# A change to a kernel

A Trainium2 kernel in raw Bass. Each change is traced through the code before it is run; then its result is given, and at the end why.

## The inputs

From the reference program:

~~~python
D_MODEL = 1024
BATCH = 1
SEQ = 256
DEPTH = 2
GRID_W = 64
CTX_LEN = 256
A_WIDTH = D_MODEL // 4
A_GROUPS = 4
A_GDIM = A_WIDTH // A_GROUPS
CHUNK = 128
B_HEAD_DIM = 64
B_HEADS = (D_MODEL // 2) // B_HEAD_DIM
B_KV_HEADS = B_HEADS // 4
B_WIDTH = B_HEADS * B_HEAD_DIM
WINDOW = 128
BLOCK = 128
C_V_DIM = 64
C_QK_DIM = C_V_DIM // 2
C_HEADS = (D_MODEL // 4) // C_V_DIM
C_WIDTH = C_HEADS * C_V_DIM
Q_BLOCK = 128
MIX_WIDTH = A_WIDTH + B_WIDTH + C_WIDTH
PROJ_SIZES = (2 * A_WIDTH, B_WIDTH, B_KV_HEADS * B_HEAD_DIM, B_KV_HEADS * B_HEAD_DIM,
              C_HEADS * 2 * C_QK_DIM, C_HEADS * 2 * C_QK_DIM, C_WIDTH)
PROJ_WIDTH = sum(PROJ_SIZES)
D_FF = 256 * ((8 * D_MODEL // 3 + 255) // 256)
CONV_W = 3
ROPE_BASE = 10000.0
EPS = 1e-6
N_MIXERS = 2
N_HEADS = 8
KV_HEADS = 2
GROUP = N_HEADS // KV_HEADS
HEAD_DIM = D_MODEL // N_HEADS
Q_DIM = N_HEADS * HEAD_DIM
KV_DIM = KV_HEADS * HEAD_DIM
AXIS_DIM = HEAD_DIM // 2
AXIS_PAIRS = AXIS_DIM // 2
D_FF_2 = 2816
def setup_inputs(seed=0):
    out = dict(first_inputs(seed))
    for name, value in second_inputs(seed + 1).items():
        if name != "x":
            out[name + "_2"] = value
    return out
def setup_inputs(seed=0):
    import zlib
    import numpy as np
    out = dict(_drawn_inputs(seed))
    spreads = {}
    factors = {'b_ada': 3.798,
     'norm1_g': 8.0,
     'norm2_g': 8.0,
     'a_bs': 8.0,
     'b_qnorm': 8.0,
     'b_knorm': 8.0,
     'b_sink': 8.0,
     'c_qnorm': 8.0,
     'c_knorm': 8.0,
     'c_lam': 8.0,
     'c_subln': 56.928,
     'conv_b': 8.0,
     'g_pre_mix_2': 3.428,
     'g_post_mix_2': 21.528,
     'g_post_ffn_2': 23.712,
     'g_q_2': 21.843,
     'g_k_2': 23.475,
     'b_pool_2': 64.0,
     'pool_scale_2': 29.264,
     'conv_b_2': 28.447,
     'b_mod_2': 3.312,
     'g_pre_ffn_2': 7.162}
    for name, (base, spread) in spreads.items():
        noise = np.random.default_rng([zlib.crc32(name.encode()), seed]).standard_normal(out[name].shape)
        drawn = base * np.exp(spread * noise) if base else spread * noise
        out[name] = __import__('jax').numpy.asarray(drawn.astype(out[name].dtype))
    for name, factor in factors.items():
        out[name] = (out[name] * factor).astype(out[name].dtype)
    return out
~~~

## The kernel

This version passes the check below. Parts that the changes do not touch are left out, as marked.

~~~python
import math
from contextlib import ExitStack
import numpy as np
import concourse.bass as bass
from concourse import mybir
F32, F32R, BF16 = mybir.dt.float32, mybir.dt.float32r, mybir.dt.bfloat16
ALU = mybir.AluOpType
ACT = mybir.ActivationFunctionType
AX = mybir.AxisListType
P = 128
D = 1024
KT = D // P
SEQ = 256
# ... lines 14 to 16 left out
NLAYER = 4
IS_L = [True, True, False, False]
TN = [512, 512, 512, 256]
TT = [512, 256, 256, 256]
LAM_INIT = [0.8 - 0.6 * math.exp(-0.3 * i) for i in range(2)]
NEG = -float(2 ** 100)
NPROJ = [16, 16, 12, 4]
NOUT = [8, 8, 8, 0]
NUP = 2 * FT
DOWN_KT = [6, 5, 6, 5]
NDOWN = 4 * KT
LAYER_BLOCKS = [NPROJ[l] + NOUT[l] + NUP + NDOWN for l in range(NLAYER)]
BASE = [sum(LAYER_BLOCKS[:l]) for l in range(NLAYER + 1)]
# ... lines 30 to 33 left out
LAYER_TILES = [TPROJ[l] + NOUT[l] + NUP + KT for l in range(NLAYER)]
TBASE = [sum(LAYER_TILES[:l]) for l in range(NLAYER + 1)]
# ... lines 36 to 43 left out
ROUNDS = [(0, "n1"), (0, "n2"), (1, "n1"), (1, "n2"), (2, "n1"), (2, "p1"), (2, "n2"), (2, "p2"),
          (3, "n1"), (3, "p1"), (3, "n2"), (3, "p2")]
ROUND = {k: i for i, k in enumerate(ROUNDS)}
# ... lines 47 to 58 left out
POST = {k: i for i, k in enumerate([r for r in ROUNDS if r[1][0] == "p"])}
# ... lines 60 to 74 left out
LT = {"c64": 0, "s64": 256, "c32": 512, "s32": 768, "perm64": 1024, "perm32": 1152, "mask0": 1280, "mask1": 1408}
# ... lines 76 to 88 left out
    col, at = {}, 0
# ... lines 90 to 98 left out
def build(nc, A):
    ctx = ExitStack()
    with ctx:
        origin = (nc.sbuf_base + 31) // 32 * 32
        top = [origin]
        def sb(name, shape, dt=F32, at=None):
            size = 4
            for s in shape[1:]:
                size *= s
            if dt == BF16:
                size //= 2
            if at is None:
                at = top[0]
                top[0] += (size + 31) // 32 * 32
            return nc.alloc_sbuf_tensor_at(name, shape, dt, offset=at)
        X = sb("X", [P, KT, 512])
        hhat = top[0]
        HH = sb("HH", [P, KT, 512], F32R)
        HL = sb("HL", [P, KT, 512], F32R)
# ... lines 118 to 124 left out
        SQ = sb("SQ", [P, 2, 512], at=yat)
        NT = sb("NT", [P, 2, 512], at=yat + 4096)
        ACC = sb("ACC", [P, 512], at=yat + 4096)
        NORM = {512: sb("NORM512", [P, 4, 512], at=yat), 256: sb("NORM256", [P, 4, 256], at=yat + 4096)}
# ... lines 129 to 133 left out
        DER = sb("DER", [P, 4, KT, 2])
# ... lines 135 to 139 left out
        w0 = top[0]
# ... lines 141 to 144 left out
        GW = {"A": GWA, "B": sb("GWB", [P, 4, 512], at=w0 + 69632)}
# ... lines 146 to 168 left out
        TAB = sb("TAB", [P, 1536], at=w0 + 77824)
        WST = sb("WST", [P, 4, P], at=w0 + 83968)
        BS = sb("BS", [P, 2, P], at=w0 + 86016)
        BFC = sb("BFC", [P, 3, P], BF16, at=w0 + 87040)
        SM = sb("SM", [P, 576], at=w0 + 87808)
        AVS = sb("AVS", [P, 4, 256], at=w0 + 65536)
        RE = sb("RE", [P, 2, 512], at=w0 + 43008 + 4096)
        SQK = sb("SQK", [P, 10, 512], at=w0)
        SV = sb("SV", [P, 4, 256], at=w0 + 51200)
        SOT = sb("SOT", [P, 2, 1024], at=w0 + 65536)
        YB = sb("YB", [P, KT, 256], at=w0 + 57344)
# ... lines 180 to 186 stand in the diff
            return ctx.enter_context(nc.semaphore(name))
        vec_in, cst_in, x_in, ctx2_in, lam_in = sem("vec_in"), sem("cst_in"), sem("x_in"), sem("ctx2_in"), sem("lam_in")
        tab_in = [sem(f"tab_in{l}") for l in range(NLAYER)]
        raw_ready = [sem(f"raw_ready{s}") for s in range(4)]
        hi_done, lo_done, blk_used, drained = sem("hi_done"), sem("lo_done"), sem("blk_used"), sem("drained")
        mw_ready = [sem(f"mw_ready{c}") for c in range(4)]
        gw_ready = {k: sem(f"gw_ready_{k}") for k in GW}
# ... lines 194 to 199 left out
        sq_ready, stat_mm, rs_ready, rr_ready, rb_ready = (sem("sq_ready"), sem("stat_mm"), sem("rs_ready"),
                                                           sem("rr_ready"), sem("rb_ready"))
        nt_ready, nh_ready, nl_ready, resid = sem("nt_ready"), sem("nh_ready"), sem("nl_ready"), sem("resid")
# ... lines 203 to 217 left out
        c_sq, av_sq, pooled, pool_hi, post_t = sem("c_sq"), sem("av_sq"), sem("pooled"), sem("pool_hi"), sem("post_t")
        def vec(l, name, k=0, n=1):
            c = VCOL[l, name] + k
            return VEC[:, c:c + n]
# ... lines 222 to 225 left out
        def mod(l, part, kt, cond=0):
            return MOD[:, 48 * l + 8 * part + kt, cond:cond + 1]
# ... lines 228 to 268 left out
        def slots(l):
            out, nq = [], TT[l] // P
            for j in range(8 * nq):
                qt, h, kind = j // 8, j % 8 // 2, "cb"[j % 2]
                S = dict(j=j, kind=kind, qt=qt, h=h, keys=(0, 512) if qt < 2 else (256, 512), u=2 * j, first=h == 0,
# ... lines 274 to 287 left out
        SLOTS = [slots(0), slots(1)]
# ... lines 289 to 340 left out
        LATE = [k for k in ROUNDS if k == (3, "p1") or not IS_L[k[0]] and k[1] == "n2" or k == (3, "n1")]
        EARLY = {ROUND[k]: n for n, k in enumerate([k for k in ROUNDS if k not in LATE])}
        def after_norm(key):
            l, which = key
# ... lines 345 to 350 left out
        def stats_done(r):
            return sum(1 if k in EARLY else 8 for k in range(r + 1))
# ... lines 353 to 357 left out
        def _(sp):
# ... lines 359 to 364 left out
            def load(n4, s, src, kts):
                if not (isinstance(n4, int) and n4 == 0):
                    sp.wait_ge(lo_done, 4 * n4 - 3 + s)
                sp.dma_start(RAW[s][:, 0:kts, :].rearrange("p a b -> p (a b)"), src).then_inc(raw_ready[s], 16)
            def stack(l, q):
                t = proj_tokens(l, L_QK[q])
                sp.wait_ge(qc_lo, 4 * l + q + 1)
                for r in range(4):
                    h, to = 2 * (q % 2) + r % 2, 32 * (r ^ 1)
                    pairs = [(SCKH[:, h], SCKH[:, h]), (SCKL[:, h], SCKL[:, h])] if q < 2 else [(SCQ[:, h], QCL[q])]
                    for a, b in pairs:
                        sp.dma_start(a[to:to + 32, 0:t].bitcast(F32), b[32 * r:32 * r + 32, 0:t].bitcast(F32)
                                     ).then_inc(stacked[q], 16)
            for l in range(NLAYER):
                if l < 3:
                    base = sum(NPROJ[:l])
                    if l == 0:
                        for c in range(4):
                            sp.dma_start(MW[:, 2 * c:2 * c + 2].rearrange("p a b c -> p (a b c)"),
                                         A["wmod0"][P * c:P * c + P, :]).then_inc(mw_ready[c], 16)
# ... lines 385 to 399 left out
                with sp.Fori(0, KT, 1) as m:
                    for s in range(4):
                        k0 = sum(DOWN_KT[:s])
                        load(DOWN0[l] // 4 + m, s,
                             A["wdn"][bass.ds((KT * l + m) * P, P), k0 * P:(k0 + DOWN_KT[s]) * P], DOWN_KT[s])
            for kt in range(KT):
                sp.wait_ge(resid, 8 * 3 + kt + 1)
                sp.dma_start(A["out"][:, 256 * kt:256 * kt + 256], X[:, kt, 0:256]).then_inc(stored, 16)
            sp.wait_ge(stored, 16 * KT)
        @block.gpsimd
        def _(gp):
            gp.dma_start(LP[:].rearrange("p a b c -> p (a b c)"), A["lam"]).then_inc(lam_in, 16)
            def unit(g, kt):
                u, row = unit_index(g, kt), (8 * (g - 1) + kt) * P
                if unit_before(u) is not None:
                    gp.wait_ge(gw_used, unit_before(u) + 1)
                gp.dma_start(GW[HOME[u]][:].rearrange("p a b -> p (a b)"), A["wmod1"][row:row + P, :]
                             ).then_inc(gw_ready[HOME[u]], 16)
            def fetch(g, n, to, ready):
                row = (8 * (g - 1) + n // 2) * P
                gp.dma_start(to.rearrange("p a b -> p (a b)"),
                             A["wmod1"][row:row + P, 1024 * (n % 2):1024 * (n % 2) + 1024]).then_inc(ready, 16)
            def tables(l):
                if l:
                    gp.wait_ge(blk_used, BASE[l])
                if IS_L[l]:
                    gp.dma_start(TAB[:], A["tab_l"]).then_inc(tab_in[l], 16)
                    gp.dma_start(WST[:].rearrange("p a b -> p (a b)"), A["ws"][P * l:P * l + P, :]).then_inc(
                        tab_in[l], 16)
                    gp.dma_start(BS[:].rearrange("p a b -> p (a b)"), A["bs"][P * l:P * l + P, :]).then_inc(
                        tab_in[l], 16)
# ... lines 431 to 437 stand in the diff
                c = 120 + col[qk_names[l][q]]
                k = total([9, 9, 10], l) + q
                gp.wait_ge(qrr, k + 1)
                if q >= 2:
                    gp.wait_ge(qrb, k - 1)
                gp.tensor_copy(RE[:, q % 2, 0:nt * P].rearrange("p (a b) -> p a b", b=P // nh),
                               SM[:, c:c + nt * nh].unsqueeze(2).broadcast_to((P, nt * nh, P // nh))
# ... lines 445 to 454 left out
            gp.wait_ge(cst_in, 32)
            gp.wait_ge(mw_ready[3], 16)
# ... lines 457 to 461 left out
            for kt in range(1, 8):
                gp.wait_ge(blk_used, OUT0[0] + kt)
                unit(3, kt)
            gp.wait_ge(blk_used, DOWN0[0])
            for n in range(32):
                if n >= 6:
                    gp.wait_ge(weighed_v, n - 5)
# ... lines 469 to 471 left out
            gp.wait_ge(weighed_v, 32)
            unit(6, 0)
            for kt in range(1, 5):
                gp.wait_ge(blk_used, OUT0[1] + kt)
                unit(6, kt)
            gp.wait_ge(blk_used, UP0[1] + 4)
            for kt in range(5, 8):
                unit(6, kt)
            gp.dma_start(X[:, :, 256:512], A["ctx2"].rearrange("p (k t) -> p k t", k=KT)).then_inc(ctx2_in, 16)
            gp.wait_ge(blk_used, DOWN0[1])
            for kt in range(7):
                gp.wait_ge(blk_used, DOWN0[1] + 4 * kt)
# ... lines 484 to 488 left out
            for kt in range(3, 8):
                gp.wait_ge(blk_used, OUT0[2] + kt - 2)
# ... lines 491 to 493 left out
            gp.wait_ge(blk_used, UP0[2] + 4)
            for kt in range(4, 8):
                unit(9, kt)
            gp.wait_ge(blk_used, DOWN0[2])
            for kt in range(8):
                gp.wait_ge(blk_used, DOWN0[2] + min(4 * kt, 24))
# ... lines 500 to 505 left out
        def _(act):
            act_f = nc.scalar.activation
            def hi_split(n4, s, kts):
                act.wait_ge(raw_ready[s], 16 * n4 + 16)
                if not (isinstance(n4, int) and n4 == 0):
                    act.wait_ge(blk_used, 4 * n4 - 3 + s)
                act_f(WH[s][:, 0:kts, :], RAW[s][:, 0:kts, :], ACT.Copy).then_inc(hi_done, 1)
            def ahead(n):
                if n + 4 < BASE[NLAYER]:
                    hi_split((n + 4) // 4, (n + 4) % 4, block_kts(n + 4))
            def row_out(g):
# ... lines 517 to 523 left out
                    act.wait_ge(sel_done, g)
                act_f(ROW[:], GB[:], ACT.Copy).then_inc(gb_ev, 1)
            def first_squares(kt):
                if kt == 0:
                    act.wait_ge(x_in, 32)
                if kt > 2:
                    act.wait_ge(acc_done, kt - 2)
                act_f(SQ[:, kt % 2, :] if kt else ACC[:], X[:, kt, :], ACT.Square).then_inc(acc_sq, 1)
# ... lines 532 to 545 stand in the diff
                nt = (TN[l] if which == "n1" else TT[l]) // P
                act.wait_ge(stat_mm, stats_done(r))
                if r:
                    act.wait_ge(rr_ready, r)
                act_f(RS[:, 0:nt], STAT[:, 0:nt], ACT.Sqrt, scale=1.0 / D, bias=epsc).then_inc(rs_ready, 1)
            def norm_hi(key):
                l, which = key
                t = TN[l] if which == "n1" else TT[l]
                part = 0 if which == "n1" else 3
                base = norm_count[ROUND[key]]
                if key == (1, "n1"):
                    row_out(4)
                elif key == (2, "n1"):
                    act.wait_ge(gw_used, unit_index(7, 3) + 1)
# ... lines 560 to 573 stand in the diff
                            row_out(TURNED[key])
                if key != (0, "n1"):
                    roots(key)
                if key[1][0] == "n":
                    norm_hi(key)
                for n in after_norm(key):
                    ahead(n - 4)
            def warm(func):
                act_f(WARM[:, warmed[0]:warmed[0] + 1], epsc, func)
                warmed[0] += 1
            def tile_squares(l, which, m, a, bank):
# ... lines 585 to 588 left out
                if not first and (EARLY[r] or not isinstance(m, int) or m > 2):
                    act.wait_ge(acc_done, 7 * EARLY[r] + m - 2)
                out = ACC[:, 0:t] if first else SQ[:, a, 0:t]
                if not IS_L[l]:
                    act_f(out, bank[:, 0:t], ACT.Square).then_inc(acc_sq, 1)
                    return
                act.wait_ge(drained, (TOUT0[l] if which == "out" else TDOWN0[l]) + m + 1)
                if isinstance(m, int):
                    act_f(out, X[:, m, 0:t], ACT.Square).then_inc(acc_sq, 1)
                else:
                    act_f(SQ[:, a:a + 1, 0:t], X[:, bass.ds(m, 1), 0:t], ACT.Square).then_inc(acc_sq, 1)
            warmed = [0]
            def proj(l):
                col, _, _ = scols[l]
                nq = total([9, 9, 10], l)
                part = PART0[l]
                for i in range(NSLOT[l]):
                    q = i - QS[l]
                    if IS_L[l] and 0 <= q - 4 < 4:
                        k, t = q - 4, proj_tokens(l, L_QK[q - 4])
                        act.wait_ge(qnorm, nq + k + 1)
                        for h in range(2 * (k % 2), 2 * (k % 2) + 2):
                            act_f((SCKH if k < 2 else SCQ)[:, h, 0:t], QC[k][:, 0:t], ACT.Copy).then_inc(qc_hi, 1)
                    if IS_L[l] and q == 2:
                        act.wait_ge(av_sq, 2 * l + 2)
                        act_f(SM[:, 104:104 + TT[l] // 32], SM[:, 240:240 + TT[l] // 32], ACT.Sqrt, scale=1.0 / 64,
                              bias=epsc).then_inc(av_rs, 1)
                    if i < TPROJ[l] - IS_L[l]:
# ... lines 617 to 619 left out
                        if T["last"]:
                            act.wait_ge(blk_used, n + T["blocks"])
                        else:
                            part += 1
                            act.wait_ge(tile_mm, part)
                        if name in qk_names[l]:
                            if nq + q >= 2:
                                act.wait_ge(qstat, nq + q - 1)
                            act_f(SQ[:, q % 2, 0:t], bank[:, 0:t], ACT.Square).then_inc(qsq, 1)
                            act_f(qk_tile(l, q)[:, 0:t], bank[:, 0:t], ACT.Copy, scale=vec(l, qk_kind(l, name)[3])
                                  ).then_inc(drained, 1)
                        elif name[:2] == "au":
                            act_f(AU[:, int(name[2]), 0:t], bank[:, 0:t], ACT.Gelu_apprx_tanh).then_inc(drained, 1)
                        else:
                            to = {"bv": VV, "av0": AV, "v0": SV}[name]
                            nqs, w = len(T["qs"]), P * T["blocks"]
                            act_f(to[:, T["qs"][0]:T["qs"][0] + nqs, :],
                                  bank[:, 0:nqs * w].rearrange("p (a b) -> p a b", b=w),
                                  ACT.Gelu_apprx_tanh if name == "av0" else ACT.Copy).then_inc(drained, 1)
                    root, _ = lagged(l, i)
                    if root is not None:
# ... lines 641 to 644 left out
                        act_f(SM[:, c:c + w], STAT[:, c:c + w], ACT.Sqrt, scale=1.0 / {"b": 64, "c": 32, "s": P}[kind],
                              bias=epsc).then_inc(qrs, 1)
# ... lines 647 to 653 left out
                    if IS_L[l] and i == 5:
                        act.wait_ge(tab_in[l], 48)
                        for k in range(3):
                            src = ident if k == 0 else TAB[:, LT[f"mask{k - 1}"]:LT[f"mask{k - 1}"] + P]
# ... lines 658 to 664 left out
            def weave(l):
                S, nq = SLOTS[l], TT[l] // P
                ub, ib = total(NUNIT, l), total(NITEM, l)
                def exps(s):
                    nk = s["keys"][1] - s["keys"][0]
                    for m in range(2):
# ... lines 671 to 675 left out
                        act_f(PB[:, u % 4, 0:nk], SB[u % 4][:, 0:nk], ACT.Exp, bias=SM[:, 320 + s["at"] + m:321 + s["at"] + m],
                              scale=-1.0, accum_out=SM[:, 384 + s["at"] + m:385 + s["at"] + m]).then_inc(p_done, 1)
# ... lines 678 to 684 left out
                def mean_roots():
                    act.wait_ge(c_sq, total([4, 2], l) + nq)
                    act_f(SM[:, 544:544 + 4 * nq], SM[:, 528:528 + 4 * nq], ACT.Sqrt, scale=1.0 / 64,
                          bias=epsc).then_inc(c_rs, 1)
                def mix_hi(j):
                    out, src = mix_out(l, j, HH)
# ... lines 691 to 753 left out
            def w_up(l):
                t = TT[l]
                def body(i, last):
                    for j in range(2):
# ... lines 758 to 772 left out
                        if IS_L[l]:
# ... lines 774 to 777 left out
                            act_f(yv, banks[s0 + 1][:, 0:t], ACT.Identity, scale=v_w, bias=cbv).then_inc(affine, 1)
# ... lines 779 to 781 left out
                        else:
                            act.wait_ge(drained, TUP0[l] + 4 * i + s0 + 2)
                        mid = MIDH[t][:, pair, :] if isinstance(i, int) else MIDH[t][:, bass.ds(pair, 1), :]
                        act_f(mid, yv if isinstance(i, int) else Y[:, 2 * j + 1:2 * j + 2, 0:t], ACT.Copy).then_inc(
# ... lines 786 to 790 left out
            def w_down(l):
                def body(i, last):
                    if last:
                        warm(ACT.Sqrt)
                    for a in range(2):
                        for s in range(4):
                            n4 = DOWN0[l] // 4 + 2 * i + a
                            act.wait_ge(blk_used, 4 * n4 + s + 1)
                            if s == 3 and not IS_L[l]:
# ... lines 800 to 802 left out
                                src = banks[a][:, 0:256] if isinstance(i, int) else \
# ... lines 804 to 806 left out
                                act_f(yb, src, ACT.Copy, scale=gate).then_inc(drained, 1)
# ... lines 808 to 819 left out
            act_f(CV[:, 0:4 * KT], CV[:, 0:4 * KT], ACT.Silu).then_inc(cv_ready, 1)
            for l in range(2):
                act.wait_ge(lam_dots, l + 1)
                act_f(LAM[:, l, 0:2], LAM[:, l, 0:2], ACT.Exp).then_inc(lam_exp, 1)
# ... lines 824 to 828 left out
            for l in range(NLAYER):
                norm((l, "n1"))
                if l == 0:
                    for s in (1, 2, 3):
                        hi_split(0, s, 8)
                if l < 3:
                    proj(l)
                    weave(l) if IS_L[l] else attention(l)
                    w_out(l)
                else:
                    act.wait_ge(gw_used, unit_index(10, 3) + 1)
# ... lines 840 to 846 stand in the diff
                norm((l, "n2"))
                if l == 0:
                    row_out(3)
                w_up(l)
                w_down(l)
                if not IS_L[l]:
                    norm((l, "p2"))
        @block.vector
        def _(dve):
            v = nc.vector
            links = [0]
            def link(ins):
                ins.then_inc(chain, 1)
                links[0] += 1
                dve.wait_ge(chain, links[0])
            def lo_split(n4, s, kts):
                dve.wait_ge(hi_done, 4 * n4 + s + 1)
                v.tensor_tensor(WL[s][:, 0:kts, :], RAW[s][:, 0:kts, :], WH[s][:, 0:kts, :].bitcast(F32),
                                ALU.subtract).then_inc(lo_done, 1)
            def ahead(n):
                if n + 4 < BASE[NLAYER]:
                    lo_split((n + 4) // 4, (n + 4) % 4, block_kts(n + 4))
            def mod_apply(g, second):
# ... lines 870 to 873 left out
                v.tensor_tensor(m, m, t, ALU.add).then_inc(mod_add, 1)
                dve.wait_ge(mod_add, g + 1)
            def derive(l, slot):
# ... lines 877 to 885 left out
                link(ins)
            def roots(r, nt):
                dve.wait_ge(rs_ready, r + 1)
                v.reciprocal(RR[:, 0:nt], RS[:, 0:nt]).then_inc(rr_ready, 1)
                dve.wait_ge(rb_ready, r + 1)
            def norm(key):
                l, which = key
                t = TN[l] if which == "n1" else TT[l]
                r = ROUND[key]
                if key in TURNED:
# ... lines 896 to 903 stand in the diff
                        if c >= 2:
                            dve.wait_ge(resid, base + 2 * c - 2)
                        out = NORM[256][:, 2 * (c % 2):2 * (c % 2) + 2, :]
                        if key == (3, "p1"):
                            for e in range(2):
                                ins = v.scalar_tensor_tensor(out=out[:, e, :], in0=YB[:, 2 * c + e, :],
                                                             scalar=DER[:, 2, 2 * c + e, 0:1], in1=RB[:, 0:256],
                                                             op0=ALU.mult, op1=ALU.mult)
                        else:
                            ins = v.tensor_tensor(out, YB[:, 2 * c:2 * c + 2, :],
                                                  RB[:, 0:256].unsqueeze(1).broadcast_to((P, 2, 256)), ALU.mult)
                        ins.then_inc(post_t, 1)
                    def add_back(c):
                        dve.wait_ge(post_t, base // 2 + c + 1)
                        x = X[:, 2 * c:2 * c + 2, 0:256]
                        v.tensor_tensor(x, x, NORM[256][:, 2 * (c % 2):2 * (c % 2) + 2, :], ALU.add).then_inc(resid, 2)
# ... lines 920 to 923 left out
                    add_back(3)
                    for n in after_norm(key):
                        ahead(n - 4)
                    return
                slot, part = (0, 0) if which == "n1" else (1, 3)
                base = norm_count[r]
                def lo(kt):
# ... lines 931 to 938 stand in the diff
                                                     scalar=mod(l, part, kt, s), in1=HH[:, kt, cols].bitcast(F32),
                                                     op0=ALU.add, op1=ALU.subtract)
# ... lines 941 to 947 stand in the diff
                                                     scalar=DER[:, slot, kt, s:s + 1], in1=RB[:, cols],
                                                     op0=ALU.mult, op1=ALU.mult)
                    ins.then_inc(nt_ready, 1)
                    if kt >= 2:
                        lo(kt - 2)
                lo(KT - 2)
                lo(KT - 1)
                for n in after_norm(key):
                    ahead(n - 4)
            def proj(l):
# ... lines 958 to 960 left out
                def v_squares():
                    n = TT[l] // P
                    dve.wait_ge(drained, TBASE[l] + QS[l])
                    v.tensor_tensor(AVS[:, 0:n, :], AV[:, 0:n, :], AV[:, 0:n, :], ALU.mult).then_inc(av_sq, 1)
                    dve.wait_ge(av_sq, 2 * l + 1)
                    v.tensor_reduce(SM[:, 240:240 + 4 * n], AVS[:, 0:n, :].rearrange("p a (g c) -> p (a g) c", c=64),
                                    AX.X, ALU.add).then_inc(av_sq, 1)
                def v_means():
# ... lines 969 to 972 left out
                    v.tensor_tensor(o, o, SM[:, 224:224 + 4 * n].unsqueeze(2).broadcast_to((P, 4 * n, 64)),
                                    ALU.mult).then_inc(vn_ready, 1)
                def gated(b):
# ... lines 976 to 981 left out
                    v.tensor_tensor(AU[:, b, 0:t], AU[:, b, 0:t], NT[:, b, 0:t], ALU.mult).then_inc(amul, 1)
                def rope(q):
# ... lines 984 to 989 left out
                    v.tensor_tensor(x, x, NT[:, q % 2, 0:256], ALU.add).then_inc(qrope, 1)
                for i in range(NSLOT[l]):
# ... lines 992 to 1000 left out
                    if norm_q is not None:
# ... lines 1002 to 1005 left out
                        v.tensor_tensor(x, x, RB[:, 0:nt * P], ALU.mult).then_inc(qnorm, 1)
                    if root is not None:
                        if root == 0:
                            dve.wait_ge(tab_in[l], 48 if IS_L[l] else 16)
# ... lines 1010 to 1024 left out
            def weave(l):
                S, nq = SLOTS[l], TT[l] // P
# ... lines 1027 to 1095 left out
                def mix_lo(j):
                    out, src = mix_out(l, j, HL)
                    hi = mix_out(l, j, HH)[0].bitcast(F32)
# ... lines 1099 to 1186 left out
            def w_up(l):
# ... lines 1188 to 1191 left out
                def body(i, last):
                    for j in range(2):
# ... lines 1194 to 1201 left out
                        def taps(which):
                            y, b = seg(Y[:, 2 * j + which, 0:t]), seg(banks[s0 + which][:, 0:t])
                            per = 2 if IS_L[l] else 1
                            dve.wait_ge(affine, affine_base(l) + per * pair + which + 1)
                            v.scalar_tensor_tensor(out=y[:, :, 1:256], in0=b[:, :, 0:255], scalar=w(0, which),
                                                   in1=y[:, :, 1:256], op0=ALU.mult, op1=ALU.add).then_inc(tap0, 1)
                            dve.wait_ge(tap0, affine_base(l) + per * pair + which + 1)
                            v.scalar_tensor_tensor(out=y[:, :, 0:255], in0=b[:, :, 1:256], scalar=w(2, which),
                                                   in1=y[:, :, 0:255], op0=ALU.mult, op1=ALU.add).then_inc(drained, 1)
# ... lines 1211 to 1213 left out
                        if IS_L[l]:
                            taps(1)
                            dve.wait_ge(silu_done, pg + 1)
                            dve.wait_ge(drained, TUP0[l] + 4 * i + s0 + 2)
                            v.tensor_tensor(yv, yv, yg, ALU.mult).then_inc(prod, 1)
                        else:
                            dve.wait_ge(silu_done, pg + 1)
                            dve.wait_ge(blk_used, 4 * n4 + s0 + 2)
                            v.tensor_tensor(yv, banks[s0 + 1][:, 0:t], yg, ALU.mult).then_inc(drained, 1)
                        lo_split(n4 + 1, s0 + 1, DOWN_KT[s0 + 1] if last else 8)
                        dve.wait_ge(mid_hi, pg + 1)
                        if isinstance(i, int):
                            v.tensor_tensor(MIDL[t][:, pair, :], yv, MIDH[t][:, pair, :].bitcast(F32),
                                            ALU.subtract).then_inc(mid_lo, 1)
                        else:
                            v.tensor_tensor(MIDL[t][:, bass.ds(pair, 1), :], Y[:, 2 * j + 1:2 * j + 2, 0:t],
                                            MIDH[t][:, bass.ds(pair, 1), :].bitcast(F32),
                                            ALU.subtract).then_inc(mid_lo, 1)
                loop(dve, FT // 2, body)
            def weigh(n):
# ... lines 1234 to 1237 left out
                if n % 16 < 2:
                    v.tensor_scalar(acc, WINV[n % 6][:], c, None, ALU.mult).then_inc(weighed_v, 1)
                else:
                    dve.wait_ge(weighed_v, n - 1)
                    v.scalar_tensor_tensor(out=acc, in0=WINV[n % 6][:], scalar=c, in1=acc, op0=ALU.mult,
                                           op1=ALU.add).then_inc(weighed_v, 1)
            def w_down(l):
                def body(i, last):
                    for a in range(2):
                        for s in range(4):
                            n4 = DOWN0[l] // 4 + 2 * i + a
                            if s == 3 and IS_L[l]:
                                dve.wait_ge(blk_used, 4 * n4 + s + 1)
# ... lines 1251 to 1260 left out
                            if s == 0 and not (isinstance(i, int) and i == 0):
                                accumulate(l, "down", 2 * i + a - 1, 1 - a)
                            if l < 3 and a == 1 and s == 0 and isinstance(i, int) and i == 0:
                                mod_apply((3, 6, 9)[l], int(l > 0))
                if l == 0:
                    for i in range(KT // 2):
                        body(i, i == KT // 2 - 1)
# ... lines 1268 to 1312 stand in the diff
            for l in range(2):
                dve.wait_ge(lam_exp, l + 1)
                link(v.tensor_tensor(LAM[:, l, 2:3], LAM[:, l, 1:2], LAM[:, l, 0:1], ALU.subtract))
                link(v.tensor_scalar(LAM[:, l, 2:3], LAM[:, l, 2:3], -LAM_INIT[l], None, ALU.add))
                v.tensor_scalar(SK[:, l, :], vec(l, "sink", 0, 8), -1.0, None, ALU.mult)
                v.tensor_scalar(vec(l, "bq"), vec(l, "bq"), -SCALE["b"], None, ALU.mult)
                v.tensor_scalar(vec(l, "cq"), vec(l, "cq"), -SCALE["c"], None, ALU.mult)
                v.tensor_scalar(LAM[:, l, 3:4], vec(l, "subln"), 1.0 - LAM_INIT[l], None, ALU.mult).then_inc(
                    lam_ready, 1)
            link(v.tensor_scalar(vec(2, "gq"), vec(2, "gq"), -SCALE["s"], None, ALU.mult))
# ... lines 1323 to 1329 left out
            for l in range(NLAYER):
                if l:
                    derive(l, 0)
                norm((l, "n1"))
                if l == 0:
                    for s in (1, 2, 3):
                        lo_split(0, s, 8)
                if l < 3:
# ... lines 1338 to 1345 stand in the diff
                w_up(l)
                w_down(l)
                if not IS_L[l]:
                    norm((l, "p2"))
        @block.tensor
        def _(pe):
            mm = nc.tensor.matmul
            def products(s, kts, bank, t, k0=0, H=HH, L=HL, first=True, stop=True, w0=0, ready=None, ks=None):
# ... lines 1354 to 1402 left out
            def acc_sum(r, t):
                pe.wait_ge(acc_done, 7 * EARLY[r] + 7)
                for q in range(t // P):
                    ins = mm(STAT[:, q:q + 1], ACC[:, P * q:P * q + P], cst("ones"), start=True, stop=True)
                ins.then_inc(stat_mm, 1)
            def norm_sum(r, kt, a, t, first, at=0):
                late = 8 * sum(k not in EARLY for k in range(r))
                pe.wait_ge(sq_ready, late + kt + 1)
                for q in range(t // P):
                    ins = mm(STAT[:, q:q + 1], SQ[:, a, at + P * q:at + P * q + P], cst("ones"), start=first and q == 0,
                             stop=True, skip_group_check=True)
                ins.then_inc(stat_mm, 1)
            def norm_sums(key):
                l, which = key
                r = ROUND[key]
                nt = (TN[l] if which == "n1" else TT[l]) // P
# ... lines 1419 to 1425 stand in the diff
                if key in FILL_ROOT:
                    fill(*FILL_ROOT[key])
                pe.wait_ge(rr_ready, r + 1)
                for q in range(nt):
                    ins = nc.tensor.transpose(RB[:, P * q:P * q + P], RR[:, q:q + 1].broadcast_to((P, P)), ident)
                ins.then_inc(rb_ready, 1)
                if key in FILL_SPREAD:
                    fill(*FILL_SPREAD[key])
                if key == (1, "n1"):
# ... lines 1435 to 1439 left out
            def proj(l):
                names = qk_names[l]
                base = norm_count[ROUND[l, "n1"]]
                col, _, _ = scols[l]
                nq = total([9, 9, 10], l)
                def sums(q):
                    kind, nh, nt, _ = qk_kind(l, names[q])
                    pe.wait_ge(qsq, nq + q + 1)
                    if nq + q:
                        pe.wait_ge(qrs, nq + q)
                    w = {"b": cst("blk64", 0, 2), "c": cst("blk32", 0, 4), "s": cst("ones")}[kind]
                    for t in range(nt):
                        c = col[names[q]] + nh * t
                        ins = mm(STAT[:, c:c + nh], SQ[:, q % 2, P * t:P * t + P], w, start=True, stop=True)
                    ins.then_inc(qstat, 1)
# ... lines 1455 to 1461 left out
                def rotate(q):
                    kind = qk_kind(l, names[q])[0]
                    c = {"b": LT["perm64"], "c": LT["perm32"], "s": ST["perm128"]}[kind]
                    pe.wait_ge(drained, TBASE[l] + QS[l] + q + 1)
# ... lines 1466 to 1523 left out
            def weave(l):
                S, nq = SLOTS[l], TT[l] // P
# ... lines 1526 to 1672 left out
            def w_out(l):
# ... lines 1674 to 1678 left out
                for m in range(8):
                    n = OUT0[l] + m
                    pe.wait_ge(lo_done, n + 1)
                    if m >= 4:
                        pe.wait_ge(drained, TOUT0[l] + m - 3)
                    products(n % 4, 8, banks[OUT_BANKS[l][m % 4]], TT[l], first=m >= len(begun),
                             ks=begun[m] if m < len(begun) else None).then_inc(blk_used, 1)
# ... lines 1686 to 1690 left out
            def w_up(l):
                t = TT[l]
                def body(i, last):
                    n4 = UP0[l] // 4 + i
                    for s in range(4):
                        pe.wait_ge(lo_done, 4 * n4 + s + 1)
                        pe.wait_ge(drained, TUP0[l] + 4 * i + s - 3)
                        products(s, 8, banks[s], t, ready=(nl_ready, nbase) if s == 0 else None).then_inc(blk_used, 1)
                nbase = norm_count[ROUND[l, "n2"]]
# ... lines 1700 to 1702 left out
            def w_down(l):
                t = TT[l]
                def body(i, last):
                    for a in range(2):
                        n4 = DOWN0[l] // 4 + 2 * i + a
                        pe.wait_ge(drained, TDOWN0[l] + 2 * i + a - 1)
                        for s in range(4):
                            pe.wait_ge(lo_done, 4 * n4 + s + 1)
                            k0 = sum(DOWN_KT[:s])
                            products(s, DOWN_KT[s], banks[a], t, k0=k0, H=MIDH[t], L=MIDL[t], first=s == 0,
                                     stop=s == 3, ready=(mid_lo, 2 + FT * l + k0) if isinstance(i, int) and i == 0
                                     and a == 0 else None).then_inc(blk_used, 1)
# ... lines 1715 to 1731 left out
            for l in range(NLAYER):
# ... lines 1733 to 1738 left out
                else:
                    base = norm_count[ROUND[3, "n1"]]
                    for b in range(4):
                        pe.wait_ge(lo_done, BASE[3] + b + 1)
                        pe.wait_ge(nl_ready, base + 2 * b + 2)
                        for e in range(2):
                            o = 2 * b + e
                            if o >= 4:
# ... lines 1747 to 1752 stand in the diff
                w_up(l)
                w_down(l)
                if not IS_L[l]:
                    norm_sums((l, "p2"))
def _constants():
    c = np.zeros((P, NCST), np.float32)
    c[:, CCOL["ident"]:CCOL["ident"] + P] = np.eye(P)
    c[:, CCOL["ones"]] = 1
# ... lines 1761 to 1771 left out
def _rope(d):
    n = d // 4
    inv = (np.float32(10000.0) ** (-np.arange(n, dtype=np.float32) / np.float32(n))).astype(np.float32)
# ... lines 1775 to 1777 left out
    for p in range(P):
        a, part, j = (p % d) // (2 * n), (p % (2 * n)) // n, p % n
# ... lines 1780 to 1791 left out
def _layout(i):
# ... lines 1793 to 1806 left out
    at = {"au": 0, "av": 256, "bq": 512, "bk": 1024, "bv": 1152, "cq": 1280, "ck": 1536, "cv": 1792}
# ... lines 1808 to 1843 left out
    t["vec"] = f(np.concatenate(v, axis=1))
    t["lam"] = f(np.broadcast_to(i["c_lam"].reshape(1, 256), (P, 256)))
    c64, s64, p64 = _rope(64)
    c32, s32, p32 = _rope(32)
    q, k = np.arange(P)[:, None], np.arange(P)[None, :]
    m0 = np.where(k > q, -NEG, 0).astype(np.float32)
    m1 = np.where(k < q, -NEG, 0).astype(np.float32)
    t["tab_l"] = f(np.concatenate([c64, s64, c32, s32, p64, p32, m0, m1], axis=1))
    t["tab_s"] = f(np.concatenate(_rope(128), axis=1))
# ... lines 1853 to 1861 stand in the diff
    from concourse.bass_utils import run_bass_kernel_spmd
    nc = bacc.Bacc("TRN2", target_bir_lowering=False, num_devices=1)
    arrays, aps = {}, {}
    for name, a in _layout(inputs).items():
        arrays[f"in_{name}"] = a
        aps[name] = nc.dram_tensor(f"in_{name}", a.shape, mybir.dt.from_np(a.dtype), kind="ExternalInput").ap()
    aps["out"] = nc.dram_tensor("out_x", (P, KT * SEQ), F32, kind="ExternalOutput").ap()
# ... lines 1869 to 1872 left out
~~~

## The check

Each version is built for the chip and then run in the instruction-level simulator with its race detector on. The run must end, and the outputs must be finite and agree with the reference within bounds. A version can fail by a data race, a semaphore race, a deadlock, NaN or inf, wrong values, a read of memory that it has not written, or a refusal by the build. The simulator fills memory that was never written with NaN and refuses most reads of bytes that still belong to an earlier tile.

## Change 1, to the kernel above

~~~diff
--- before.py
+++ after.py
@@ -180,7 +180,7 @@
         PADW = 16 + 256
         HG = sb("HG", [P, KT, 256], at=w0)
         PW = [sb(f"PW{k}", [P, KT, PADW], at=w0 + 8192 + k * KT * PADW * 4) for k in range(3)]
-        CNT = sb("CNT", [P, 4, 256], at=w0 + 36864)
+        EDGE = sb("EDGE", [P, 4, 2, 8], at=w0 + 36864)
         banks = [ctx.enter_context(nc.psum_tensor(f"B{i}", [P, 512], F32)) for i in range(8)]
         GB, MODP, STAT, RB = banks[4], banks[5], banks[6], banks[7]
         def sem(name):
@@ -431,7 +431,7 @@
                 elif l == 2:
                     gp.dma_start(TAB[:, 0:640], A["tab_s"]).then_inc(tab_in[l], 16)
                 else:
-                    gp.dma_start(CNT[:].rearrange("p a b -> p (a b)"), A["cnt"]).then_inc(tab_in[l], 16)
+                    gp.dma_start(EDGE[:].rearrange("p a b c -> p (a b c)"), A["edge"]).then_inc(tab_in[l], 16)
             def spread(l, q):
                 col, _, _ = scols[l]
                 _, nh, nt, _ = qk_kind(l, qk_names[l][q])
@@ -532,14 +532,21 @@
             def late_squares(key, c):
                 l, which = key
                 r = ROUND[key]
-                if which[0] == "p":
-                    act.wait_ge(drained, TBASE[l] + 2 * c + 2)
-                else:
-                    act.wait_ge(resid, 8 * (POST[l - 1, "p2"] if which == "n1" else POST[l, "p1"]) + 2 * c + 2)
+                act.wait_ge(resid, 8 * (POST[l - 1, "p2"] if which == "n1" else POST[l, "p1"]) + 2 * c + 2)
                 if c >= 2:
                     act.wait_ge(stat_mm, stats_done(r) - 10 + 2 * c)
-                src = YB[:, 2 * c:2 * c + 2, :] if which[0] == "p" else X[:, 2 * c:2 * c + 2, 0:256]
-                act_f(SQ[:, c % 2, :].rearrange("p (a b) -> p a b", b=256), src, ACT.Square).then_inc(sq_ready, 2)
+                act_f(SQ[:, c % 2, :].rearrange("p (a b) -> p a b", b=256), X[:, 2 * c:2 * c + 2, 0:256], ACT.Square).then_inc(sq_ready, 2)
+            def pool_out(g):
+                done = stats_done(ROUND[3, "p1"]) - 8
+                act.wait_ge(blk_used, BASE[3] + g + 1)
+                for o in (2 * g, 2 * g + 1):
+                    if o >= 4:
+                        act.wait_ge(stat_mm, done + o - 3)
+                    act_f(SQ[:, o // 2 % 2, 256 * (o % 2):256 * (o % 2) + 256], banks[o % 4][:, 0:256], ACT.Square,
+                          scale=vec(3, "pscale", o), bias=vec(3, "bpool", o)).then_inc(sq_ready, 1)
+                for o in (2 * g, 2 * g + 1) if g < 3 else ():
+                    act_f(YB[:, o, :], banks[o % 4][:, 0:256], ACT.Identity, scale=vec(3, "pscale", o),
+                          bias=vec(3, "bpool", o)).then_inc(drained, 1)
             def roots(key):
                 l, which = key
                 r = ROUND[key]
@@ -560,14 +567,12 @@
                 for kt in range(KT):
                     act.wait_ge(nt_ready, base + kt + 1)
                     for s in range(segs[t]):
-                        if key == (3, "n1"):
-                            act_f(PW[0][:, kt, 8:264], NORM[t][:, kt % 4, :], ACT.Identity, bias=mod(l, part, kt, 0))
-                        out = HG[:, kt, :] if key == (3, "n1") else HH[:, kt, 256 * s:256 * s + 256]
+                        out = PW[0][:, kt, 8:264] if key == (3, "n1") else HH[:, kt, 256 * s:256 * s + 256]
                         ins = act_f(out, NORM[t][:, kt % 4, 256 * s:256 * s + 256],
                                     ACT.Identity, bias=mod(l, part, kt, s))
                     ins.then_inc(nh_ready, 1)
             def norm(key):
-                if key in LATE:
+                if key in LATE and key != (3, "p1"):
                     for c in range(KT // 2):
                         late_squares(key, c)
                         if c == 2 and key in TURNED:
@@ -840,7 +845,12 @@
                     for g in range(4):
                         act.wait_ge(pooled, g + 1)
                         act_f(HH[:, 2 * g:2 * g + 2, 0:256], HG[:, 2 * g:2 * g + 2, :], ACT.Copy).then_inc(pool_hi, 1)
-                    for b in range(4):
+                        if g:
+                            pool_out(g - 1)
+                        if g > 1:
+                            ahead(BASE[3] + g - 2)
+                    pool_out(3)
+                    for b in (2, 3):
                         ahead(BASE[3] + b)
                 if not IS_L[l]:
                     norm((l, "p1"))
@@ -896,8 +906,14 @@
                     mod_apply(TURNED[key], 1)
                     for slot in {(2, "n2"): (1, 3), (3, "n1"): (2,), (3, "n2"): (1, 3)}[key]:
                         derive(l, slot)
+                if key == (3, "n1"):
+                    v.memset(PW[0][:, :, 0:8], 0.0)
+                    link(v.memset(PW[0][:, :, 264:272], 0.0))
                 if r:
                     roots(r, t // P)
+                if key == (3, "n1"):
+                    pool()
+                    return
                 if which[0] == "p":
                     base = 8 * POST[key]
                     def post(c):
@@ -931,8 +947,6 @@
                     dve.wait_ge(nh_ready, base + kt + 1)
                     if key == (1, "n1") and kt == 0:
                         dve.wait_ge(wsum_mm, 2)
-                    if key == (3, "n1"):
-                        return
                     for s in range(segs[t]):
                         cols = slice(256 * s, 256 * s + 256)
                         ins = v.scalar_tensor_tensor(out=HL[:, kt, cols], in0=NORM[t][:, kt % 4, cols],
@@ -941,7 +955,7 @@
                     ins.then_inc(nl_ready, 1)
                 for kt in range(KT):
                     if kt >= 4:
-                        dve.wait_ge(nh_ready if key == (3, "n1") else nl_ready, base + kt - 3)
+                        dve.wait_ge(nl_ready, base + kt - 3)
                     for s in range(segs[t]):
                         cols = slice(256 * s, 256 * s + 256)
                         ins = v.scalar_tensor_tensor(out=NORM[t][:, kt % 4, cols], in0=X[:, kt, cols],
@@ -1268,45 +1282,61 @@
                 else:
                     loop(dve, KT // 2, body, peel=True)
                 accumulate(l, "down", 7, 1)
-            def pool(l):
+            def pool():
                 nbase = norm_count[ROUND[3, "n1"]]
+                H = PW[0]
+                def scaled(kt):
+                    if kt >= 4:
+                        dve.wait_ge(nh_ready, nbase + kt - 3)
+                    v.scalar_tensor_tensor(out=NORM[256][:, kt % 4, :], in0=X[:, kt, 0:256], scalar=DER[:, 0, kt, 0:1],
+                                           in1=RB[:, 0:256], op0=ALU.mult, op1=ALU.mult).then_inc(nt_ready, 1)
+                def sums(g):
+                    k = slice(2 * g, 2 * g + 2)
+                    dve.wait_ge(nh_ready, nbase + 2 * g + 2)
+                    a, lo, hi = H, 1, PADW
+                    link(v.tensor_tensor(PW[1][:, k, 1:PADW], H[:, k, 0:PADW - 1], H[:, k, 1:PADW], ALU.add))
+                    for n in range(g):
+                        a, b, h = PW[1 + n % 2], PW[2 - n % 2], 1 << n
+                        lo, hi = lo + h, hi - h
+                        link(v.tensor_tensor(b[:, k, lo:hi], a[:, k, lo - h:hi - h], a[:, k, lo + h:hi + h], ALU.add))
+                def less_token(g):
+                    k, h, S = slice(2 * g, 2 * g + 2), 1 << g, PW[1 + g % 2]
+                    for side, c in ((0, 8), (1, 264 - h)):
+                        link(v.tensor_tensor(S[:, k, c:c + h], S[:, k, c:c + h],
+                                             EDGE[:, g, side:side + 1, 0:h].broadcast_to((P, 2, h)), ALU.mult))
+                    v.scalar_tensor_tensor(out=HG[:, k, :], in0=S[:, k, 8:264], scalar=0.5 / h, in1=H[:, k, 8:264],
+                                           op0=ALU.mult, op1=ALU.subtract).then_inc(pooled, 1)
                 def pool_lo(g):
                     dve.wait_ge(pool_hi, g + 1)
                     v.tensor_tensor(HL[:, 2 * g:2 * g + 2, 0:256], HG[:, 2 * g:2 * g + 2, :],
                                     HH[:, 2 * g:2 * g + 2, 0:256].bitcast(F32), ALU.subtract).then_inc(nl_ready, 2)
-                v.memset(PW[0][:, :, 0:8], 0.0)
-                link(v.memset(PW[0][:, :, 264:272], 0.0))
-                dve.wait_ge(nh_ready, nbase + 8)
+                for kt in range(6):
+                    scaled(kt)
                 dve.wait_ge(tab_in[3], 16)
-                order = [(0, 1, 0), (1, 2, 1), (2, 0, 2), (0, 1, 4)]
-                lo_, hi_ = 0, PADW
-                for g, (a, b, h) in enumerate(order):
-                    k0 = 2 * g
-                    if h == 0:
-                        lo_, hi_ = 1, PADW
-                        left, right = PW[a][:, k0:, 0:PADW - 1], PW[a][:, k0:, 1:PADW]
-                    else:
-                        lo_, hi_ = lo_ + h, hi_ - h
-                        left, right = PW[a][:, k0:, lo_ - h:hi_ - h], PW[a][:, k0:, lo_ + h:hi_ + h]
-                    link(v.tensor_tensor(PW[b][:, k0:, lo_:hi_], left, right, ALU.add))
-                    s = PW[b][:, k0:k0 + 2, 8:264]
-                    link(v.tensor_tensor(s, s, CNT[:, g, :].unsqueeze(1).broadcast_to((P, 2, 256)), ALU.mult))
-                    v.tensor_tensor(HG[:, k0:k0 + 2, :], s, HG[:, k0:k0 + 2, :], ALU.subtract).then_inc(pooled, 1)
-                    if g:
-                        pool_lo(g - 1)
+                sums(0)
+                scaled(6)
+                scaled(7)
+                less_token(0)
+                for g in range(1, 4):
+                    sums(g)
+                    pool_lo(g - 1)
+                    less_token(g)
+                ahead(BASE[3])
                 pool_lo(3)
-                for o in range(KT):
-                    dve.wait_ge(blk_used, BASE[3] + o // 2 + 1)
-                    v.tensor_scalar(YB[:, o, :], banks[o % 4][:, 0:256], vec(3, "bpool", o), vec(3, "pscale", o),
-                                    ALU.add, ALU.mult).then_inc(drained, 1)
-                    if o % 2:
-                        ahead(BASE[3] + o // 2)
+                ahead(BASE[3] + 1)
+                for o in (6, 7):
+                    dve.wait_ge(blk_used, BASE[3] + 4)
+                    v.tensor_scalar(YB[:, o, :], banks[o % 4][:, 0:256], vec(3, "pscale", o), vec(3, "bpool", o),
+                                    ALU.mult, ALU.add).then_inc(drained, 1)
+                for b in (2, 3):
+                    ahead(BASE[3] + b)
             v.memset(CV[:, 4 * KT:], 0.0).then_inc(cv_ready, 1)
             for k in range(2):
                 v.memset(LAM[:, 0, k:k + 1], 0.0).then_inc(mid_lo, 1)
             dve.wait_ge(mid_lo, 2)
             dve.wait_ge(lam_in, 16)
             dve.wait_ge(vec_in, 32)
+            v.tensor_tensor(vec(3, "bpool", 0, KT), vec(3, "bpool", 0, KT), vec(3, "pscale", 0, KT), ALU.mult)
             link(v.tensor_tensor(LPM[:], LP[:, :, 0:4:2, :], LP[:, :, 1:4:2, :], ALU.mult))
             for l in range(2):
                 v.tensor_reduce(LAM[:, l, 0:2], LPM[:, l], AX.X, ALU.add).then_inc(lam_dots, 1)
@@ -1338,8 +1368,6 @@
                     proj(l)
                     weave(l) if IS_L[l] else attention(l)
                     w_out(l)
-                else:
-                    pool(l)
                 if not IS_L[l]:
                     norm((l, "p1"))
                 norm((l, "n2"))
@@ -1419,7 +1447,7 @@
                 if r == 0:
                     acc_sum(r, 512)
                 elif key in LATE:
-                    for kt in range(KT):
+                    for kt in range(6 if key == (3, "p1") else 0, KT):
                         if kt == 6 and key in TURNED:
                             mod_turn(TURNED[key])
                         norm_sum(r, kt, kt // 2 % 2, 256, kt == 0, 256 * (kt % 2))
@@ -1747,6 +1775,8 @@
                                 pe.wait_ge(drained, TBASE[3] + o - 3)
                             ins = products(b, 2, banks[o % 4], 256, k0=2 * b, w0=2 * e)
                         ins.then_inc(blk_used, 1)
+                        for kt in (2 * b - 2, 2 * b - 1) if b else ():
+                            norm_sum(ROUND[3, "p1"], kt, kt // 2 % 2, 256, kt == 0, 256 * (kt % 2))
                 if not IS_L[l]:
                     norm_sums((l, "p1"))
                 norm_sums((l, "n2"))
@@ -1853,9 +1883,12 @@
     t["ws"] = f(i["a_ws"].transpose(0, 3, 1, 2).reshape(2 * P, 4 * P))
     t["bs"] = f(np.repeat(i["a_bs"].reshape(2, 2, 2, P), 64, axis=2).transpose(0, 2, 1, 3).reshape(2 * P, 2 * P))
     tt = np.arange(SEQ)
-    cnt = [np.minimum(tt + w // 2, SEQ) - np.maximum(tt - w // 2, 0) for w in (2, 4, 8, 16)]
-    inv = (1.0 / np.stack(cnt)).astype(np.float32).reshape(1, -1)
-    t["cnt"] = f(np.broadcast_to(inv, (P, 4 * SEQ)))
+    edge = np.ones((4, 2, 8), np.float32)
+    for g in range(4):
+        h = 1 << g
+        cnt = (np.minimum(tt + h, SEQ) - np.maximum(tt - h, 0)).astype(np.float32)
+        edge[g, 0, 0:h], edge[g, 1, 0:h] = 2 * h / cnt[0:h], 2 * h / cnt[SEQ - h:]
+    t["edge"] = f(np.broadcast_to(edge.reshape(1, -1), (P, 64)))
     return t
 def kernel(**inputs):
     import concourse.bacc as bacc
~~~

### Trace

1. The hunks in order.
- `CNT` [P,4,256] becomes `EDGE` [P,4,2,8] at w0+36864, loaded by gpsimd on `tab_in[3]`.
- ScalarE: `late_squares` loses its "p" branch. New `pool_out(g)` reads banks[o%4], writes SQ and YB, and increments `sq_ready` and `drained`.
- `norm_hi` for (3,"n1") writes PW[0] only. `norm` skips late squares for (3,"p1"). The layer-3 block interleaves HH copies, `pool_out` and `ahead`.
- VectorE: the pad memsets move into `norm`, which calls a rewritten `pool()` and returns.
- Prologue: `bpool *= pscale` in VEC.
- TensorE: six p1 `norm_sum` calls move into the pool matmul loop. `norm_sums` keeps kt 6 and 7.
- Host: the `edge` table.

2. Window arithmetic. PADW=272, and H holds tokens at columns 8..263 with zero pads.
- The first add gives PW[1][i]=H[i-1]+H[i] on 1..271.
- n=0: PW[1] to PW[2], h=1, lo,hi=2,271, reads 1..269 and 3..271.
- n=1: PW[2] to PW[1], 4..268, reads 2..266 and 6..270.
- n=2: PW[1] to PW[2], 8..264 inclusive (lo=8, hi=265), reads 4..260 and 12..268.
All reads lie inside written ranges. The final buffer is PW[1], PW[2], PW[1], PW[2] for g=0..3, which equals `PW[1 + g % 2]`.

3. Counts. cnt=min(t+h,256)-max(t-h,0) is short of 2h for t<h and t>256-h. The edge columns 8..8+h and 264-h..264 cover both sets. Edge factor 2h/cnt times `0.5 / h` is 1/cnt. `scalar_tensor_tensor` gives S*(0.5/h)-H, the old mean minus token. H is no longer overwritten, as the sums write only PW[1] and PW[2]. `EDGE` is read after `dve.wait_ge(tab_in[3], 16)`, and the slice [P,1,h] broadcasts to (P,2,h).

4. Bias folding. Old: (bank+bpool)*pscale. New: bank*pscale+bpool*pscale, with func(scale*in+bias) on ScalarE and mult then add on VectorE. The prologue product follows `wait_ge(vec_in, 32)`. It has no increment of its own, but the linked instruction behind it on the same FIFO queue completes later, and the readers sit three layers on.

5. Counters. `nt_ready` gets 8 from `scaled`. `nh_ready` gets 8. `nl_ready` gets 4×2 from `pool_lo`. `sq_ready` gets 8 from `pool_out`, one per o, and `norm_sum` waits `late + kt + 1`. `drained` gets 6 from ScalarE (g<3) and 2 from VectorE. Totals match the old ones.

6. Is there a cycle? VectorE order: scaled 0..5, sums0 (nh≥2), scaled 6, 7 (nh≥3, 4), less0, sums1, pool_lo0 (pool_hi≥1), and on. ScalarE issues the first HH copy only after all of `norm_hi`, which needs nt≥8, and scaled 7 precedes pool_lo0. ScalarE then runs copy0, copy1, pool_out(0), which needs blk_used B+1 (B=BASE[3]), which needs pool_lo0. TensorE b=1 needs nl≥4 (pool_lo1, after copy1), then norm_sum 0, 1 after pool_out(0). pool_out(2) waits `stat_mm` done+1 and done+2, given in b=1. pool_out(3) waits done+3, done+4, given in b=2 after pool_out(1). VectorE `ahead(B)` needs ScalarE `ahead(B)` at g=2, which needs only pooled≥3. `ahead(B+1)` follows pool_out(2), which needs pool_lo2, issued earlier. No cycle forms.

7. SQ reuse. o=4 overwrites SQ[:,0,0:256], read by norm_sum kt=0, whose increment is done+1 = done+o-3. The first writes (o=0..3) follow blk_used B+1, after TensorE's n1 sums. STAT start at kt=0 follows `roots` of n1 through rr_ready. These close.

8. TensorE rewrites of banks. o=4 into bank 0 waits `drained` TBASE[3]+1, the Identity of o=0, which follows the Square of o=0 on ScalarE's FIFO queue. o=5, 6, 7 wait +2, +3, +4 in the same way. HG[:,k] is written by `less_token` once and read after `pooled`.

9. Banks 2 and 3 on the last trip. Question: who reads them after b=3 ends?
- ScalarE `pool_out(3)`: `act.wait_ge(blk_used, BASE[3] + g + 1)` is B+4. The `stat_mm` waits done+3 and done+4 were met during b=2. It then runs `act_f(SQ[...], banks[o % 4][:, 0:256], ACT.Square, ...)` for o=6 (bank 2) and o=7 (bank 3).
- VectorE: `dve.wait_ge(blk_used, BASE[3] + 4)`, then `v.tensor_scalar(YB[:, o, :], banks[o % 4][:, 0:256], ...)` for o=6, 7.
Both streams are released by the same increment and read the same columns of bank 2, then bank 3, on all 128 partitions.

10. Does any wait separate them? VectorE's last wait on ScalarE before the loop is `hi_done` inside `ahead(B+1)`. ScalarE issues that split at g=3, before `pool_out(3)`. ScalarE's last wait on VectorE is `pooled` ≥4, earlier than the loop. `sq_ready` is awaited only by TensorE, and ScalarE's `drained` wait left with the "p" branch of `late_squares`. In the old code ScalarE squared YB in SBUF after that wait and VectorE alone read these banks. The Trainium skill, "PSUM — Partial Sum Buffer", states that two engines on one bank × quadrant at once raise `PSUM_COLLISION`, a ScalarE read against a VectorE read included, and that the colliding readers mostly get wrong data. The two reads here are unordered on every schedule.

11. `drained` mixing. VectorE's two increments need B+4. ScalarE's Identity for o=4, 5 needs only B+3, and VectorE passes `hi_done` of `ahead(B+1)` first, which ScalarE issues after pool_out(2). So counts +5, +6 are ScalarE's and +7, +8 are VectorE's. TensorE's waits in the pool, up to +4, are for counts below both. The meaning of each value is fixed.

12. YB readers. `post(c)` reads YB after `roots`: rb_ready follows rs_ready, which ScalarE increments after its Identity writes. VectorE's own YB 6, 7 writes are followed by `ahead` instructions. Any `drained` wait before `post` is in lines left out.

13. Pad memsets. They now run before `roots` of (3,"n1"). PW[0] lies at w0+8192, in bytes earlier phases used. VectorE has by then finished p2 of layer 2, whose `roots` waited on TensorE after all `w_down` matmuls. The layout of the other w0 tensors is left out. The `link` orders the pads before `sums`.

14. Weighing. Arithmetic, counters and liveness hold. The one fault shown by the printed lines is the pair of unordered ScalarE and VectorE reads of banks 2 and 3, freed by the same `blk_used` value. It is a read against a read, so it depends on the detector applying the bank rule to reads, which the hardware rule does include. The forecast is a PSUM bank conflict at o=6 of the layer-3 pool.

Verdict before the run: it fails with a data race (chance of passing: 36 in 100).

### Result

The version failed with a data race.

~~~text
PsumBankConflict: PSUM bank conflict (core 0): Activation READ(B2) and the earlier DVE READ(B2) both use PSUM bank 2, partitions 0-31, and nothing orders them: the earlier instruction is DVE instruction #1494 and engine Activation is only synchronized with DVE instructions through #1492.
Prior Instruction I-6559 : DVE TensorScalarPtr wait:S[blk_used]>=300 out=[dt.float32@YB_136_set+1536:[[2048, 128], [1, 256]]] in=[dt.float32@B2_set:[[512, 128], [1, 256]], dt.float32@VEC_65_set+684:[[686, 128], [1, 1]], dt.float32@VEC_65_set+676:[[686, 128], [1, 1]]] op0=AluOpType.mult reverse0=False op1=AluOpType.add reverse1=False apply_transpose=False is_tensor_scalar_addr=False is_scalar_tensor_tensor=False is_tensor_tensor_scan=False negate_second_output=False  update:S[drained]++1
Current Instruction I-3612 : ACT Activation wait:S[stat_mm]>=26 out=[dt.float32@SQ_60_set+512:[[1024, 128], [1, 256]]] in=[dt.float32@B2_set:[[512, 128], [1, 256]], dt.float32@VEC_65_set+676:[[686, 128], [1, 1]], dt.float32@VEC_65_set+684:[[686, 128], [1, 1]], 0] func=ActivationFunctionType.Square  update:S[sq_ready]++1
~~~

## Trying a fix

Steps 9 and 10 found this. DVE's `blk_used>=300` is `BASE[3] + 4`, reading B2 for `YB` o=6; Activation's `stat_mm>=26` is `done + o - 3`, its Square of B2. VectorE must wait for each Square, including bank 3's; `sq_ready` already counts them.

~~~diff
--- before.py
+++ after.py
@@ -1327,4 +1327,5 @@
                 for o in (6, 7):
                     dve.wait_ge(blk_used, BASE[3] + 4)
+                    dve.wait_ge(sq_ready, 8 * sum(k not in EARLY for k in range(ROUND[3, "p1"])) + o + 1)
                     v.tensor_scalar(YB[:, o, :], banks[o % 4][:, 0:256], vec(3, "pscale", o), vec(3, "bpool", o),
                                     ALU.mult, ALU.add).then_inc(drained, 1)
~~~

Two late rounds precede (3,"p1"), so the waits are 23 and 24, exactly the Squares of o=6 and o=7. Those need `blk_used` B+4 and `stat_mm` 26 and 27, neither of which needs the two VectorE writes, so no cycle forms. Only ScalarE increments `sq_ready` in the printed lines, and no count or memory size changes. The main risk is a fault in the post norm or in left-out lines that the stopped run never reached. Chance of passing: 85 in 100.

The patched version passed the check.

The run confirms that the conflict is gone and that no reported fault was hidden behind it; the patched version was not run on a chip. The patch cures it and gives up just the overlap of the two reads of each bank. "VectorE must wait for each Square" is too strong: ScalarE waiting on `drained` for VectorE's reads would also separate them. The kept `blk_used` wait is already implied.

## Why change 1 failed

The rule comes from the Trainium skill, "PSUM — Partial Sum Buffer": two engines on one bank × quadrant at once collide, read against read included. Before the change, VectorE alone read these banks in the pool, and ScalarE squared `YB` in SBUF after its `drained` wait. A chip is harmed when the reads overlap: that page reports status 1004 and mostly wrong read data (not run).

The trace in hindsight. Steps 9 and 10 decided it, and the message settles step 14's doubt about read against read.

Step 6 is false where it says that ScalarE's `ahead(B)` "needs only pooled≥3": at g=2 ScalarE runs `pool_out(1)` first, which waits for `blk_used` B+2 and so for `pool_lo(1)`. VectorE issues `pool_lo(1)` before its own `ahead(BASE[3])`, so step 6's conclusion that no cycle forms still stands.

Step 13 is false where it says that the layout of the other `w0` tensors is left out: only part of it is. `SQK`, printed at `w0` with 20480 bytes a partition, overlaps `PW[0]`, which starts at w0+8192.

Steps 12 and 13 rested in part on left-out lines, and step 4 on queue order standing in for completion. The patched version keeps those lines unchanged, so its pass shows only that the simulator reported no fault there.

To carry over. When the evacuation of a PSUM bank is split between ScalarE and VectorE, check that any ScalarE read and any VectorE read of the same bank and quadrant are ordered: one must start after the other has completed, by a direct wait or through a chain of waits. A shared wait on the matmul's semaphore releases both and orders neither, so the two reads can collide.
